# A change to a kernel

A Trainium2 kernel in raw Bass. Each change is traced through the code before it is run; then its result is given, and at the end why.

## The inputs

From the reference program:

~~~python
D_MODEL = 1024
BATCH = 1
SEQ = 256
DEPTH = 2
GRID_W = 64
CTX_LEN = 256
N_MIXERS = 2
EPS = 1e-6
MLA_HEADS = 16
Q_LORA = 512
KV_LORA = 256
QK_NOPE = 64
QK_ROPE = 32
V_HEAD = 64
ROPE_THETA = 10000.0
Q_BLOCK = 128
SSD_EXPAND = 2
SSD_INNER = SSD_EXPAND * D_MODEL
SSD_HEADDIM = 64
SSD_HEADS = SSD_INNER // SSD_HEADDIM
SSD_GROUPS = 4
SSD_STATE = 128
SSD_CONV = 5
SSD_CONV_DIM = SSD_INNER + 2 * SSD_GROUPS * SSD_STATE
SSD_IN_DIM = SSD_INNER + SSD_CONV_DIM + 2 * SSD_HEADS
CHUNK = 128
FFN_HIDDEN = ((8 * D_MODEL // 3 + 255) // 256) * 256
kernel_name = "hybrid_mla_ssd_diffusion_block"
_drawn_inputs = setup_inputs
def setup_inputs(seed: int = 0) -> dict:
    key = jax.random.key(seed)
    ks = jax.random.split(key, 32)
    NA = (DEPTH + 1) // 2
    NB = DEPTH // 2
    f32 = jnp.float32
    nrm = lambda k, shape, s: jax.random.normal(k, shape, f32) * s
    gain = lambda k, shape: 1.0 + 0.02 * jax.random.normal(k, shape, f32)
    dt0 = jnp.exp(jax.random.uniform(ks[22], (NB, 2, SSD_HEADS), f32, math.log(1e-3), math.log(1e-1)))
    return {
        "x": nrm(ks[0], (BATCH, SEQ, D_MODEL), 1.0),
        "c": nrm(ks[1], (BATCH, D_MODEL), 1.0),
        "ctx": nrm(ks[2], (BATCH, CTX_LEN, D_MODEL), 1.0),
        "c_ctx": nrm(ks[3], (D_MODEL,), 1.0),
        "ada_w": nrm(ks[4], (DEPTH, D_MODEL, 6 * D_MODEL), D_MODEL ** -0.5),
        "ada_b": nrm(ks[5], (DEPTH, 6 * D_MODEL), 0.02),
        "norm_mix": gain(ks[6], (DEPTH, D_MODEL)),
        "norm_ffn": gain(ks[7], (DEPTH, D_MODEL)),
        "ffn_w1": nrm(ks[8], (DEPTH, D_MODEL, FFN_HIDDEN), D_MODEL ** -0.5),
        "ffn_w3": nrm(ks[9], (DEPTH, D_MODEL, FFN_HIDDEN), D_MODEL ** -0.5),
        "ffn_w2": nrm(ks[10], (DEPTH, FFN_HIDDEN, D_MODEL), FFN_HIDDEN ** -0.5),
        "mla_w_in": nrm(ks[11], (NA, D_MODEL, Q_LORA + KV_LORA + QK_ROPE), D_MODEL ** -0.5),
        "mla_q_norm": gain(ks[12], (NA, Q_LORA)),
        "mla_w_uq": nrm(ks[13], (NA, Q_LORA, MLA_HEADS * (QK_NOPE + QK_ROPE)), Q_LORA ** -0.5),
        "mla_kv_norm": gain(ks[14], (NA, KV_LORA)),
        "mla_w_ukv": nrm(ks[15], (NA, KV_LORA, MLA_HEADS * (QK_NOPE + V_HEAD)), KV_LORA ** -0.5),
        "mla_w_o": nrm(ks[16], (NA, MLA_HEADS * V_HEAD, D_MODEL), (MLA_HEADS * V_HEAD) ** -0.5),
        "ssd_w_in": nrm(ks[17], (NB, D_MODEL, SSD_IN_DIM), D_MODEL ** -0.5),
        "ssd_conv_w": nrm(ks[18], (NB, SSD_CONV, SSD_CONV_DIM), SSD_CONV ** -0.5),
        "ssd_conv_b": nrm(ks[19], (NB, SSD_CONV_DIM), 0.02),
        "ssd_dt_bias": dt0 + jnp.log(-jnp.expm1(-dt0)),
        "ssd_a_log": jnp.log(jax.random.uniform(ks[20], (NB, 2, SSD_HEADS), f32, 1.0, 16.0)),
        "ssd_d": gain(ks[21], (NB, SSD_HEADS)),
        "ssd_norm": gain(ks[23], (NB, SSD_INNER)),
        "ssd_w_o": nrm(ks[24], (NB, SSD_INNER, D_MODEL), SSD_INNER ** -0.5),
        "final_norm": gain(ks[25], (D_MODEL,)),
    }
def setup_inputs(seed=0):
    import zlib
    import numpy as np
    out = dict(_drawn_inputs(seed))
    spreads = {}
    factors = {'norm_mix': 4.543,
     'norm_ffn': 2.882,
     'mla_q_norm': 8.0,
     'mla_kv_norm': 8.0,
     'ssd_conv_b': 25.156,
     'ssd_d': 64.0,
     'ssd_norm': 36.174,
     'final_norm': 8.308}
    for name, (base, spread) in spreads.items():
        noise = np.random.default_rng([zlib.crc32(name.encode()), seed]).standard_normal(out[name].shape)
        drawn = base * np.exp(spread * noise) if base else spread * noise
        out[name] = __import__('jax').numpy.asarray(drawn.astype(out[name].dtype))
    for name, factor in factors.items():
        out[name] = (out[name] * factor).astype(out[name].dtype)
    return out
~~~

## The kernel

This version passes the check below. Parts that the changes do not touch are left out, as marked.

~~~python
import numpy as np
D = 1024
CTX = 256
LAT = 256
TOK = CTX + LAT
KD = D // 128
HEADS = 16
ROPE = 32
QKD = 96
KQ = 512 // 128
KKV = 256 // 128
HID = 2816
KH = HID // 128
# ... lines 14 to 17 left out
INNER = 2048
KI = INNER // 128
EPS = 1e-6
GRID_W = 64
PAR = {}
# ... lines 23 to 40 left out
SO = ZS + 16
F1 = SO + 2 * KD
# ... lines 43 to 50 left out
RING = 4
# ... lines 52 to 68 left out
NORM_K = [8, 2, 4, 8, 8, 0, 8, 8]
SPLIT = {3: (5, 6, 7), 4: (7,)}
NB = [sum(k for v, k in enumerate(NORM_K[:w]) if v not in SPLIT and v != 2) for w in range(len(NORM_K) + 1)]
DONE = [len([v for v in range(w) if v not in SPLIT]) for w in range(len(NORM_K) + 1)]
# ... lines 73 to 82 left out
ADD1, ADD2, ADD3, ADD4 = 11, 20, 28, 36
# ... lines 84 to 90 left out
def program(nc, a, out):
# ... lines 92 to 96 left out
    MUL, ADD, SUB = ALU.mult, ALU.add, ALU.subtract
    ds = bass.ds
    with ExitStack() as fixed:
        def sb(name, shape, dt=f32, stack=fixed):
            return stack.enter_context(nc.sbuf_tensor(name, shape, dt))
        def sem(name):
            return fixed.enter_context(nc.semaphore(name))
        X = sb("residual", [128, KD, TOK])
        raw = [sb(f"raw{i}", [128, 1024]) for i in range(RING)]
        wh = [sb(f"w_hi{i}", [128, 1024], f32r) for i in range(RING)]
        wl = [sb(f"w_lo{i}", [128, 1024], f32r) for i in range(RING)]
        T = sb("scratch", [128, 8, 512])
# ... lines 109 to 115 left out
        mod = [sb(f"mod{i}", [128, 48, 2]) for i in range(2)]
        gain = [sb(f"gain{i}", [128, 8, 2]) for i in range(4)]
        crow = sb("silu_c_rows", [128, 2, 1024])
        eps_q = sb("eps_q", [128, 1])
        bank = [fixed.enter_context(nc.psum_tensor(f"bank{i}", [128, 512], f32)) for i in range(8)]
# ... lines 121 to 124 left out
        with ExitStack() as ph:
            Hmh, Hml = (sb(f"mla_h_{p}", [128, KD, TOK], f32r, ph) for p in ("hi", "lo"))
# ... lines 127 to 131 left out
            cnh, cnl = (sb(f"c_normed_{p}", [128, KQ + KKV, TOK], f32r, ph) for p in ("hi", "lo"))
# ... lines 133 to 136 left out
            q_root, q_scale, q_neg = (sb(f"q_{p}", [128, 4], f32, ph) for p in ("root", "scale", "neg"))
            probs = sb("probs", [128, 3, 512], f32, ph)
            P2, rtmp = (T[:, 5:8, :], probs), T[:, 4, 0:LAT]
            PT = sb("probs_t", [128, 6, 256], f32, ph)
            mx, nm, ssum, rs_ = (sb(f"softmax_{p}", [128, 4], f32, ph) for p in ("max", "negmax", "sum", "inv"))
            def halves(O, j, u, r):
                return O[64 * u:64 * u + 64, ds(j, 1), :].rearrange("p o (s h t) -> p (o s) h t", s=2, h=2)[:, :, r, :]
        with ExitStack() as ph:
            H0h, H0l = (sb(f"ffn0_h_{p}", [128, KD, TOK], f32r, ph) for p in ("hi", "lo"))
            U0h, U0l = (sb(f"ffn0_hidden_{p}", [128, KH, TOK], f32r, ph) for p in ("hi", "lo"))
            vec_w = [T[:, 4 + 2 * r:6 + 2 * r, :].rearrange("p a n -> p (a n)") for r in range(2)]
            vec_prod = sb("matvec_products", [128, 1024], f32, ph)
        with ExitStack() as ph:
            et = misc
            cbf, cbb = X[:, :, 0:128], X[:, :, 128:256]
            with ExitStack() as ph2:
                H1h, H1l = (sb(f"ssd_h_{p}", [128, KD, TOK], f32r, ph2) for p in ("hi", "lo"))
# ... lines 154 to 157 left out
            with ExitStack() as ph2:
                hf = sb("h_space", [128, 2 * KD, TOK], f32, ph2)
                xs2 = sb("xs", [128, 3, GW], f32, ph2)
                hst = sb("state", [128, 2, 2, GW], f32, ph2)
            with ExitStack() as ph2:
                Hyh, Hyl = (sb(f"y_{p}", [128, KI, LAT], f32r, ph2) for p in ("hi", "lo"))
            sb("ssd_space", [128, 12304], f32, ph)
            with ExitStack() as ph2:
                ysplit = sb("y_split", [128, 4, INNER], f32r, ph2)
            xtok = sb("x_tok", [128, 4, INNER], f32, ph)
            Bt = sb("B_tok", [128, 4, GROUPS, 128], f32, ph)
            CT = sb("C_T", [128, GROUPS, LAT], f32, ph)
            zs = sb("z_gate", [128, KI, LAT], f32, ph)
            dt = sb("dt", [128, 4, 64], f32, ph)
            dtA = sb("dtA", [128, 4, 64], f32, ph)
            w6 = sb("state_w", [128, 6, SH], f32, ph)
            E = sb("decay", [128, GH, 128], f32, ph)
            Y = sb("y_tok", [128, 4, GW], f32, ph)
            def squared(g):
                return crow[:, 0 if g == 0 else 1, :]
            def hyh(k):
                at = GW * (k // 4) + LAT * (k % 2)
                return ysplit[:, k % 4 // 2, at:at + LAT]
            def hyl(k):
                at = GW * (k // 4) + LAT * (k % 2)
                return ysplit[:, 2 + k % 4 // 2, at:at + LAT]
            xsf = (T[:, 0, :], T[:, 1, :], tab[:, TAB["cos"]:NTAB], xs2[:, 0, :], xs2[:, 1, :], xs2[:, 2, :])
            def mask_at(d_):
                return hf[:, 0:KD, 128 * d_:128 * d_ + 128]
# ... lines 187 to 195 stand in the diff
        ones_set, silu_c = sem("ones_set"), sem("silu_c_done")
        ada_first = [sem(f"ada_first{i}") for i in range(ADA0 // 2)]
        ada_used = sem("ada_used")
        crow_in, crow_silu, vec_used, vec_out, vec_bias = (sem(x) for x in ("crow_in", "crow_silu", "vec_used", "vec_out", "vec_bias"))
        vec_in = [sem(f"vec_in{i}") for i in range(2)]
        row_cp, row_tr, mod_ev, mod_done = sem("row_copied"), sem("row_turned"), sem("mod_out"), sem("mod_done")
        sq_ready, sq_used, root, inv = sem("sq_ready"), sem("sq_used"), sem("rms_root"), sem("rms_inv")
        x_sq, gate_sq, gate_acc, sum_done = (sem(x) for x in ("x_squared", "gate_squared", "gate_summed", "sum_done"))
        nx, nodd = sem("over_rms"), sem("normed_odd")
        nv, nhi, nlo = sem("normed"), sem("normed_hi"), sem("normed_lo")
        proj_out = sem("proj_out")
        kr_part, kr_done = sem("kr_part"), sem("kr_done")
        q_nope, q_raw, q_ctx, q_perm, rope_part, q_rope = (sem(x) for x in ("q_nope", "q_raw", "q_ctx", "q_swapped", "rope_part", "q_roped"))
        cq_lo, kr_cp, q_rcp = sem("cq_lo"), sem("kr_copied"), sem("q_rcp")
        k_mm, k_out, v_out, v_mm = sem("k_mm"), sem("k_out"), sem("v_out"), sem("v_mm")
        dt_cp, dt_tr = sem("dt_copied"), sem("dt_turned")
        s_mm, maxed, nmax, exp_done, rcp, p_norm = (sem(x) for x in ("scores_mm", "maxed", "negmax", "exp_done", "sum_inv", "p_norm"))
        pt_mm, pt_out, o_mm, o_hi, o_lo = (sem(x) for x in ("pt_mm", "pt_out", "o_mm", "o_hi_", "o_lo_"))
        added, half_out = sem("added"), sem("half_out")
        h_sq, h_sum, h_root, h_inv, h_nv, h_nx, h_odd, h_hi, h_lo = (sem(x) for x in (
            "half_squared", "half_summed", "half_root", "half_inv", "half_normed", "half_over_rms", "half_odd", "half_hi", "half_lo"))
        silu_done, hid_f, hid_hi, hid_lo = (sem(x) for x in ("silu_done", "hid_f", "hid_hi", "hid_lo"))
        up_zero, conv_up, conv_init, conv_tap, conv_y, conv_tr, conv_ev, bt_cp = (sem(x) for x in (
            "up_zero", "conv_up", "conv_init", "conv_tap", "conv_y", "conv_tr", "conv_ev", "bt_copied"))
        dt_dve, dt_act, cum_mm, cum_exp = (sem(x) for x in ("dt_dve", "dt_act", "cum_mm", "cum_exp"))
        w6_done = sem("state_w_done")
        cb_mm, cb_done = sem("cb_mm"), sem("cb_done")
        xs_f, st_mm = sem("xs_f"), sem("states_mm")
        st_cp, st_dec, st_sum, off_mm = (sem(x) for x in ("st_copied", "st_dec", "st_sum", "off_mm"))
        mk_f, mk_b, dec_mm, dec_exp, gb, gd, wf = (sem(x) for x in (
# ... lines 226 to 231 stand in the diff
        out_done, stored = sem("out_done"), sem("stored")
        block = fixed.enter_context(nc.Block())
        @block.sync
        def _(sp):
            def load(n, s, dst_cols, src):
                if late(n, RING):
                    sp.wait_ge(w_lo, n - RING + 1)
                sp.dma_start(raw[s % RING][:, 0:dst_cols], src).then_inc(raw_loaded[s % RING], 16)
            def one(name, t):
                return a[name][ds(t, 1), :, :].rearrange("o p n -> (o p) n")
# ... lines 242 to 251 left out
            sp.dma_start(X[:, :, :], a["xT"]).then_inc(x_in, 16)
# ... lines 253 to 337 left out
            sp.wait_ge(stored, 16 * KD)
        @block.gpsimd
        def _(pool):
# ... lines 341 to 344 left out
            def accumulate(w, n):
                b = SQ[w]
                pool.wait_ge(sum_done, DONE[w])
                for k in range(1, pooled(w)):
# ... lines 349 to 352 left out
                    nc.gpsimd.tensor_tensor(T[:, ACC[w], 0:n], before, T[:, (b + k) % 2, 0:n], ADD).then_inc(sq_used, 2 if k == 1 else 1)
            def over_rms(w, src, c0, c1):
                pool.wait_ge(inv, DONE[w] + 1)
                for k in range(1, NORM_K[w], 2):
                    if k >= 5:
                        pool.wait_ge(nlo, NB[w] + k - 3)
                    nc.gpsimd.tensor_tensor(T[:, 6 + k // 2 % 2, 0:c1 - c0], src(k), T[:, 5, 0:c1 - c0], MUL).then_inc(nx, 1)
            def over_rms_half(w):
                for h, (_, c0, c1) in enumerate(HALF):
                    b = 2 * (w - 3) + h
                    pool.wait_ge(h_inv, b + 1)
                    for k in range(1, KD, 2):
                        if k >= 5:
                            pool.wait_ge(h_lo, 8 * b + k - 3)
                        nc.gpsimd.tensor_tensor(T[:, 6 + k // 2 % 2, c0:c1], X[:, k, c0:c1], T[:, 5, c0:c1], MUL).then_inc(h_nx, 1)
# ... lines 368 to 382 left out
            pool.wait_ge(hid_lo, KH)
            accumulate(4, TOK)
            over_rms_half(4)
            pool.wait_ge(added, ADD2)
            pool.wait_ge(w_used, BC)
# ... lines 388 to 424 left out
            def add_skip(m):
# ... lines 426 to 429 left out
                nc.gpsimd.tensor_tensor(y, y, T[:, 7, :], ADD).then_inc(yx, 1)
            pool.wait_ge(w_used, ZS)
# ... lines 432 to 444 left out
            for m in range(8):
                skip_x(m)
                if m < 5:
                    weigh_x(m + 3)
                add_skip(m)
                if m < 5:
                    backward(m + 3)
                    mask_forward(m + 3)
                if m in (5, 7):
                    pool.wait_ge(gate_sq, 2 if m == 5 else 3)
                    if m == 7:
                        pool.wait_ge(gate_acc, 1)
                    nc.gpsimd.tensor_tensor(squared(0), squared(0), squared(1), ADD).then_inc(gate_acc, 1)
            accumulate(6, LAT)
            over_rms(6, lambda k: X[:, k, CTX:TOK], CTX, TOK)
            accumulate(7, LAT)
        @block.scalar
        def _(act):
            A = nc.scalar.activation
            def hi(n, s):
                if isinstance(n, int) and n >= NBLK:
                    return
                act.wait_ge(raw_loaded[s % RING], 4 * (n - s % RING) + 16)
                if late(n, RING):
                    act.wait_ge(w_used, n - RING + 1)
                c = COLS[s]
                A(wh[s % RING][:, 0:c], raw[s % RING][:, 0:c], ACT.Copy).then_inc(w_hi, 1)
            def square(w, k, src):
# ... lines 473 to 475 left out
                else:
                    act.wait_ge(sum_done, DONE[w])
                A(T[:, m % 2, 0:src.shape[-1]], src, ACT.Square).then_inc(sq_ready, 1)
            def squares(w, m, q0, c0):
                act.wait_ge(added, q0 + m + 1)
                square(w, m, X[:, m, c0:TOK])
            def rms(w, n, dim):
                act.wait_ge(sum_done, DONE[w] + 1)
                if w >= 1:
                    act.wait_ge(inv, DONE[w])
                A(T[:, 4, 0:n], bank[NORM_BANK[w]][:, 0:n], ACT.Sqrt, bias=eps[:, 0:1], scale=1.0 / dim).then_inc(root, 1)
            def sqrt_table(i):
                A(spare[:, i:i + 1], eps[:, 0:1], ACT.Sqrt)
            def square_half(w, i, m, h, count):
                act.wait_ge(added, count)
                _, c0, c1 = HALF[h]
                A(T[:, SQ_AT[w, m], c0:c1], X[:, m, c0:c1], ACT.Square).then_inc(h_sq, 1)
            def rms_half(w, h):
                _, c0, c1 = HALF[h]
                act.wait_ge(h_sum, 2 * (w - 3) + h + 1)
                A(T[:, 4, c0:c1], bank[6 + h][:, 0:256], ACT.Sqrt, bias=eps[:, 0:1], scale=1.0 / D).then_inc(h_root, 1)
            def his_half(w, h, ks, hdst, gn, shift):
                m, c0, c1 = HALF[h]
                b = 2 * (w - 3) + h
                for k in ks:
                    if k % 2 == 0:
                        act.wait_ge(h_nv, 4 * b + k // 2 + 1)
                        A(hdst[:, k, c0:c1], T[:, 2 + k // 2 % 2, c0:c1], ACT.Identity, bias=shift(k, m)).then_inc(h_hi, 1)
                    else:
                        act.wait_ge(h_nx, 4 * b + k // 2 + 1)
                        v = T[:, 6 + k // 2 % 2, c0:c1]
                        A(v, v, ACT.Identity, bias=shift(k, m), scale=gn(k, m)).then_inc(h_odd, 1)
                        act.wait_ge(h_odd, 4 * b + k // 2 + 1)
                        A(hdst[:, k, c0:c1], v, ACT.Copy).then_inc(h_hi, 1)
# ... lines 510 to 527 left out
            def his(w, groups, hdst, shift, ks=None):
                t0 = groups[0][1]
                for k in ks or range(NORM_K[w]):
                    act.wait_ge(nv, NB[w] + k + 1)
# ... lines 532 to 538 left out
            def his_shared(w, groups, hdst, gn, shift):
                t0, t1 = groups[0][1], groups[-1][2]
                for k in range(NORM_K[w]):
                    if k % 2 == 0:
                        act.wait_ge(nv, NB[w] + k + 2)
                        for m, c0, c1 in groups:
                            v = T[:, 2 + k // 2 % 2, c0 - t0:c1 - t0]
                            if shift is None:
                                ins = A(hdst(k, c0, c1), v, ACT.Copy)
                            else:
                                ins = A(hdst(k, c0, c1), v, ACT.Identity, bias=shift(k, m))
                    else:
                        act.wait_ge(nx, ODD[w] + k // 2 + 1)
                        for m, c0, c1 in groups:
                            v = T[:, 6 + k // 2 % 2, c0 - t0:c1 - t0]
                            if shift is None:
                                ins = A(v, v, ACT.Copy, scale=gn(k, m))
                            else:
                                ins = A(v, v, ACT.Identity, bias=shift(k, m), scale=gn(k, m))
                        ins.then_inc(nodd, 1)
                        act.wait_ge(nodd, ODD[w] + k // 2 + 1)
                        ins = A(hdst(k, t0, t1), T[:, 6 + k // 2 % 2, 0:t1 - t0], ACT.Copy)
                    ins.then_inc(nhi, 1)
            act.wait_ge(par_in, 16)
            act.wait_ge(ones_set, 1)
            A(scm[:, :, 0:2].rearrange("p k s -> p s k"), par[:, 0:16].rearrange("p (s k) -> p s k", s=2), ACT.Silu).then_inc(silu_c, 1)
# ... lines 565 to 567 left out
            for k in range(KD):
                A(T[:, k, :], X[:, k, :], ACT.Square).then_inc(x_sq, 1)
# ... lines 570 to 577 left out
            A(crow[:, :, :], crow[:, :, :], ACT.Silu).then_inc(crow_silu, 1)
            whole = [(0, 0, TOK)]
            for t in range(7):
                act.wait_ge(w_used, IN + t + 1)
                if t == 2:
                    A(kf[64:96, 0, :], bank[0][64:96, :], ACT.Copy).then_inc(proj_out, 1)
                elif t < 2:
                    square(1, t, bank[t % 2][:, :])
                    A(cq[:, t, :], bank[t % 2][:, :], ACT.Copy).then_inc(proj_out, 1)
                else:
                    k = t - 3
                    square(2, k, bank[t % 2][:, :])
                    A(cnh[:, KKV + k, :], bank[t % 2][:, :], ACT.Copy, scale=par[:, PAR["q_norm"] + k:PAR["q_norm"] + k + 1]).then_inc(proj_out, 1)
# ... lines 591 to 595 left out
                if t == 5:
                    for b in range(1, 4):
                        A(kf[64:96, b, :], kf[64:96, 0, :], ACT.Copy).then_inc(kr_cp, 1)
            for g in range(8):
                if g < 7:
                    act.wait_ge(v_mm, g + 1)
                else:
                    act.wait_ge(w_used, VB + 2)
                A(v[:, g // 2, 512 * (g % 2):512 * (g % 2) + 512], bank[2 + g % 4][:, :], ACT.Copy).then_inc(v_out, 1)
# ... lines 605 to 645 left out
            def exps(i, p):
# ... lines 647 to 656 left out
                else:
                    for t in range(2):
                        act.wait_ge(nmax, 4 * i + t + 3)
                        A(P[:, 2, 256 * t:256 * t + 256], bank[4][:, 256 * t:256 * t + 256], ACT.Exp,
                          bias=nm[:, 2 + t:3 + t], scale=q_scale[:, t:t + 1], accum_out=ssum[:, 2 + t:3 + t]).then_inc(exp_done, 1)
# ... lines 662 to 703 left out
            def hidden(j, g, u, nt, U, n, s):
                act.wait_ge(w_used, n + 1)
                if late(g, 2):
                    act.wait_ge(hid_f, g - 1)
                A(T[:, u, 0:nt], bank[2 + 2 * u][:, 0:nt], ACT.Silu).then_inc(silu_done, 1)
                hi(n + 4, s + 4)
                hi(n + 5, s + 5)
                act.wait_ge(hid_f, g + 1)
                A(U[:, ds(j, 1), :].rearrange("p o t -> p (o t)"), T[:, 2 + u, 0:nt], ACT.Copy).then_inc(hid_hi, 1)
# ... lines 713 to 725 left out
            def conv(t, n, s, u, kind):
                seg = slice(1, 2) if kind == "C" else slice(0, 2)
                o = bank[2 + t if kind == "B" and t >= 2 else u]
                act.wait_ge(w_used, n + 1)
                if late(t, 2):
                    act.wait_ge(conv_tap, 4 * t - 4)
                if kind == "C":
                    A(up[:, u, 1, 2:258], o[:, 256:512], ACT.Copy).then_inc(conv_up, 1)
                else:
                    A(up[:, u, :, 2:258], o[:, :].rearrange("p (s t) -> p s t", s=2), ACT.Copy).then_inc(conv_up, 1)
                act.wait_ge(conv_up, t + 1)
                acc = T[:, u, :].rearrange("p (s t) -> p s t", s=2)[:, seg, :]
                A(acc, up[:, u, seg, 0:256], ACT.Identity, bias=par[:, ds(PAR["conv_b"] + t, 1)],
                  scale=par[:, ds(PAR["conv_w"] + 5 * t, 1)]).then_inc(conv_init, 1)
# ... lines 740 to 745 left out
                if kind == "C":
                    A(CT[:, t - 4:t - 3, :], acc, ACT.Silu).then_inc(conv_y, 1)
                    return
                y = T[:, 2 + u, :].rearrange("p (s t) -> p s t", s=2)[:, seg, :]
                A(y, acc, ACT.Silu).then_inc(conv_y, 1)
                if kind == "B":
                    act.wait_ge(conv_y, t + 1)
                    A(BT[:, t, :], T[:, 2 + u, 256:512], ACT.Copy).then_inc(bt_cp, 1)
            for t in range(8):
                conv(t, BC + t, BC + t, t % 2, "BC"[t // 4])
            act.wait_ge(w_used, DT + 1)
            A(dtT[:, :], bank[4][0:64, :], ACT.Copy).then_inc(dt_cp, 1)
# ... lines 758 to 761 left out
            A(V_[:, 2, :], V_[:, 1, :], ACT.Exp, scale=-1.0).then_inc(dt_act, 1)
# ... lines 763 to 773 left out
            def z_out(t):
                act.wait_ge(w_used, ZS + t + 1)
                A(zs[:, t, :], bank[z_bank(t)][:, 0:LAT], ACT.Copy).then_inc(z_cp, 1)
                hi(ZS + t + 4, ZS + t + 4)
            def z_silu(g):
                act.wait_ge(z_cp, 4 * g + 4)
                z = zs[:, 4 * g:4 * g + 4, :]
                A(z, z, ACT.Silu).then_inc(z_done, 1)
# ... lines 782 to 789 left out
            def start_state(e):
# ... lines 791 to 793 left out
                A(hst[:, e % 2, 0, :], bank[0][:, :], ACT.Copy).then_inc(st_cp, 1)
# ... lines 795 to 805 left out
            def gated_his(g):
                act.wait_ge(yt_done, 2 * g + 2)
                act.wait_ge(xs_f, 6 * g + 6)
                for k in range(4 * g, 4 * g + 4):
                    A(hyh(k), zs[:, k, :], ACT.Copy, scale=par[:, PAR["ssd_norm"] + k:PAR["ssd_norm"] + k + 1]).then_inc(hy_hi, 1)
# ... lines 811 to 823 left out
            for m in range(8):
# ... lines 825 to 833 left out
                else:
                    hi(SO + 2 * m - 8, SO + 2 * m - 8)
                    hi(SO + 2 * m - 7, SO + 2 * m - 7)
                if m < 5:
                    mask_backward(m + 3)
                if m in (1, 3, 5):
                    z_silu((m + 1) // 2)
            sqrt_table(3)
            gated_his(3)
            square_gated(3)
# ... lines 844 to 850 stand in the diff
                    n = SO + 12 + (1, 2, 4, 5).index(m)
                    hi(n, n)
                if m == 6:
                    hi(SO + 16, SO + 16)
# ... lines 855 to 867 stand in the diff
                    hi(G1 + 3 * m + r + RING, G1 + 3 * m + r + RING)
                squares(7, m, ADD3, CTX)
            rms(7, LAT, D)
        @block.vector
        def _(dve):
            V = nc.vector
            def lo(n, s):
                if isinstance(n, int) and n >= NBLK:
                    return
                dve.wait_ge(w_hi, n + 1)
                c = COLS[s]
                V.tensor_tensor(wl[s % RING][:, 0:c], raw[s % RING][:, 0:c], wh[s % RING][:, 0:c].bitcast(f32), SUB).then_inc(w_lo, 1)
            def inverse_root(w, n):
                dve.wait_ge(root, DONE[w] + 1)
                V.reciprocal(T[:, 5, 0:n], T[:, 4, 0:n]).then_inc(inv, 1)
            def norm(w, src, nk, groups, gn, hdst, ldst, shift, between=lambda k: None):
                b = NB[w]
                t0, t1 = groups[0][1], groups[-1][2]
                if w:
                    inverse_root(w, t1 - t0)
                dve.wait_ge(inv, DONE[w] + 1)
                shared = w in SHARED
                slot = (lambda k: 2 + k // 2 % 2) if shared else (lambda k: 2 + k % 2)
                def value(k):
                    if k >= (4 if shared else 2):
                        dve.wait_ge(nlo, b + k - (3 if shared else 1))
                    for m, c0, c1 in groups:
                        ins = V.scalar_tensor_tensor(T[:, slot(k), c0 - t0:c1 - t0], src(k, c0, c1), gn(k, m),
                                                     T[:, 5, c0 - t0:c1 - t0], MUL, MUL)
                    ins.then_inc(nv, 2 if shared else 1)
                def low(k):
                    dve.wait_ge(nhi, b + k + 1)
                    if shared and k % 2:
                        V.tensor_tensor(ldst(k, t0, t1), T[:, 6 + k // 2 % 2, 0:t1 - t0], hdst(k, t0, t1).bitcast(f32), SUB).then_inc(nlo, 1)
                        return
                    for m, c0, c1 in groups:
                        v, h = T[:, slot(k), c0 - t0:c1 - t0], hdst(k, c0, c1).bitcast(f32)
                        if shift is None:
                            ins = V.tensor_tensor(ldst(k, c0, c1), v, h, SUB)
                        else:
                            ins = V.scalar_tensor_tensor(ldst(k, c0, c1), v, shift(k, m), h, ADD, SUB)
                    ins.then_inc(nlo, 1)
                if shared:
                    value(0)
                    for k in range(0, nk, 2):
                        if k + 2 < nk:
                            value(k + 2)
                        low(k)
                        low(k + 1)
                    return
                between(-1)
                value(0)
                for k in range(1, nk):
                    between(k - 1)
                    value(k)
                    low(k - 1)
                between(nk - 1)
                low(nk - 1)
# ... lines 926 to 930 left out
            def ada_out(g, layer, it):
                dve.wait_ge(row_tr, g + 1)
                V.tensor_tensor(mod[layer][:, ds(4 * it, 4), :], bank[7][:, 256:384].rearrange("p (m c) -> p m c", c=32)[:, :, 0:2],
                                par[:, ds(PAR["ada_b"] + 48 * layer + 4 * it, 4)].unsqueeze(2).to_broadcast([128, 4, 2]), ADD).then_inc(mod_ev, 1)
# ... lines 935 to 943 left out
            def bias(layer, t0, t1, vectors):
                dve.wait_ge(vec_used, vectors)
                ab = par[:, PAR["ada_b"] + 48 * layer + t0:PAR["ada_b"] + 48 * layer + t1]
                V.tensor_tensor(mod[layer][:, t0:t1, :], mod[layer][:, t0:t1, :],
                                ab.unsqueeze(2).to_broadcast([128, t1 - t0, 2]), ADD).then_inc(vec_bias, 1)
            def gains(which, layer, chunk, name, ready, groups, k):
                dve.wait_ge(ready, groups)
                g = par[:, PAR[name] + 8 * layer:PAR[name] + 8 * layer + 8]
                V.scalar_tensor_tensor(gain[which][:, :, :], mod[layer][:, 8 * chunk:8 * chunk + 8, :], 1.0,
                                       g.unsqueeze(2).to_broadcast([128, 8, 2]), ADD, MUL).then_inc(mod_done, 1)
# ... lines 954 to 972 left out
            for t in range(7):
                if t >= 3:
                    k = t - 3
                    dve.wait_ge(proj_out, t + 1)
                    V.scalar_tensor_tensor(cnl[:, KKV + k, :], bank[t % 2][:, :], par[:, PAR["q_norm"] + k:PAR["q_norm"] + k + 1],
                                           cnh[:, KKV + k, :].bitcast(f32), MUL, SUB).then_inc(cq_lo, 1)
                lo(IN + t + RING, IN + t + RING)
                if t == 2:
                    dve.wait_ge(inputs_in, 32)
                    dve.wait_ge(proj_out, 3)
                    V.tensor_tensor(rtmp[64:96, :], bank[0][96:128, CTX:TOK], tab[96:128, TAB["sin"]:TAB["sin"] + LAT], MUL).then_inc(kr_part, 1)
                    V.tensor_tensor(kf[64:96, 0, CTX:TOK], kf[64:96, 0, CTX:TOK], tab[64:96, TAB["cos"]:TAB["cos"] + LAT], MUL).then_inc(kr_part, 1)
                    dve.wait_ge(kr_part, 2)
                    V.tensor_tensor(kf[64:96, 0, CTX:TOK], kf[64:96, 0, CTX:TOK], rtmp[64:96, :], ADD).then_inc(kr_done, 1)
# ... lines 987 to 994 left out
            for v in range(len(VEC_IN), VEC_HEADS):
                if v == VEC_HEADS - 1:
                    dve.wait_ge(root, DONE[2] + 1)
                    V.reciprocal(q_scale[:, :], q_root[:, :]).then_inc(inv, 1)
                    dve.wait_ge(inv, DONE[2] + 1)
# ... lines 1000 to 1004 left out
            def rotate(g, b):
# ... lines 1006 to 1009 left out
                V.tensor_tensor(rope_c[:, :], qr[:, CTX:TOK], tabv("cos", LAT), MUL).then_inc(rope_part, 1)
# ... lines 1011 to 1149 left out
            def hidden(j, g, u, nt, Uh, Ul, n, s):
                lo(n + 4, s + 4)
                dve.wait_ge(w_used, n + 2)
                dve.wait_ge(silu_done, g + 1)
                if late(g, 2):
                    dve.wait_ge(hid_lo, g - 1)
                V.tensor_tensor(T[:, 2 + u, 0:nt], bank[3 + 2 * u][:, 0:nt], T[:, u, 0:nt], MUL).then_inc(hid_f, 1)
                lo(n + 5, s + 5)
                dve.wait_ge(hid_hi, g + 1)
                V.tensor_tensor(Ul[:, ds(j, 1), :].rearrange("p o t -> p (o t)"), T[:, 2 + u, 0:nt],
                                Uh[:, ds(j, 1), :].rearrange("p o t -> p (o t)").bitcast(f32), SUB).then_inc(hid_lo, 1)
# ... lines 1161 to 1216 left out
            V.tensor_scalar(V_[:, 3, :], V_[:, 2, :], 1.0, None, ADD).then_inc(dt_dve, 1)
            dve.wait_ge(dt_dve, 3)
            V.tensor_scalar(V_[:, 5, :], V_[:, 3, :], -1.0, None, ADD).then_inc(dt_dve, 1)
# ... lines 1220 to 1222 left out
            V.tensor_tensor(V_[:, 5, :], V_[:, 5, :], V_[:, 1, :], ADD).then_inc(dt_dve, 1)
# ... lines 1224 to 1226 left out
            V.tensor_tensor(V_[:, 4, :], V_[:, 4, :], V_[:, 1, :], ADD).then_inc(dt_dve, 1)
# ... lines 1228 to 1234 left out
            V.scalar_tensor_tensor(dt[:, :, :].rearrange("p t h -> p (t h)"), V_[:, 0, :], 0.0, V_[:, 4, :], ALU.max, ADD).then_inc(dt_dve, 1)
# ... lines 1236 to 1259 left out
            def states(e):
# ... lines 1261 to 1270 left out
                V.tensor_tensor(hst[:, e % 2, 1, :], T[:, 6, :], bank[1][:, :], ADD).then_inc(st_sum, 1)
            def carried(e):
                g, d_ = divmod(e, 2)
                for z in range(2):
# ... lines 1275 to 1282 left out
                    else:
# ... lines 1284 to 1288 left out
                        V.tensor_tensor(y, y, T[:, 6, :], ADD).then_inc(y_off, 1)
# ... lines 1290 to 1305 left out
            def add_diagonal(m):
# ... lines 1307 to 1310 left out
                V.tensor_tensor(y, y, bank[4][:, :], ADD).then_inc(y_done, 1)
# ... lines 1312 to 1317 left out
            def gated_los(g):
                for k in range(4 * g, 4 * g + 4):
                    dve.wait_ge(hy_hi, k + 1)
                    V.scalar_tensor_tensor(hyl(k), zs[:, k, :], par[:, PAR["ssd_norm"] + k:PAR["ssd_norm"] + k + 1],
                                           hyh(k).bitcast(f32), MUL, SUB).then_inc(hy_lo, 1)
            def scale_add(m):
                dve.wait_ge(w_used, SO + (5 + m if m < 4 else 2 * m + 2))
                V.tensor_tensor(T[:, 2 + m % 2, 0:LAT], bank[SO_BANK[m]][:, 0:LAT], T[:, 5, 0:LAT], MUL).then_inc(so_scaled, 1)
                dve.wait_ge(so_scaled, m + 1)
                V.scalar_tensor_tensor(X[:, m, CTX:TOK], T[:, 2 + m % 2, 0:LAT], mod[1][:, 16 + m, 0:1],
                                       X[:, m, CTX:TOK], MUL, ADD).then_inc(added, 1)
# ... lines 1329 to 1347 left out
                lo(ZS + 7 + 2 * m, ZS + 7 + 2 * m)
                if m in (2, 4, 6):
                    gated_los(m // 2 - 1)
                gate(m)
                if m < 6:
                    carried(m + 2)
            lo(SO + 6, SO + 6)
            gated_los(3)
            for n in range(7, 12):
                lo(SO + n, SO + n)
# ... lines 1358 to 1365 stand in the diff
                    lo(SO + 16, SO + 16)
# ... lines 1367 to 1379 stand in the diff
                add(G1 + 3 * m + 3, m, m % 2, 1, 5, xlat)
                lo(G1 + 3 * m + 2 + RING, G1 + 3 * m + 2 + RING)
            dve.wait_ge(added, ADD4)
            dve.wait_ge(root, DONE[7] + 1)
            V.reciprocal(T[:, 5, 0:LAT], T[:, 4, 0:LAT]).then_inc(inv, 1)
            dve.wait_ge(inv, DONE[7] + 1)
            for k in range(KD):
                V.scalar_tensor_tensor(yout[:, k, :], X[:, k, CTX:TOK], par[:, PAR["final"] + k:PAR["final"] + k + 1],
                                       T[:, 5, 0:LAT], MUL, MUL).then_inc(out_done, 1)
        @block.tensor
        def _(pe):
            mm = nc.tensor.matmul
            def three(o, lh, ll, rh, rl, first, final):
                mm(o, lh, rl, start=first, stop=False)
                mm(o, lh, rh, start=False, stop=False)
                return mm(o, ll, rh, start=False, stop=final)
            def tile(n, s, o, h, l, k0, nk, first, final):
                pe.wait_ge(w_lo, n + 1)
                for k in range(nk):
                    w = slice(128 * k, 128 * k + 128)
                    last = three(o, wh[s % RING][:, w], wl[s % RING][:, w], h(k0 + k), l(k0 + k),
                                 first and k == 0, final and k == nk - 1)
                return last
            def pair(n, outs, h, l, nk, per, base):
                pe.wait_ge(w_lo, n + 2 * per)
                for k in range(nk):
                    pe.wait_ge(nlo, base + k + 1)
                    r, w = divmod(k, 8)
                    w = slice(128 * w, 128 * w + 128)
                    for i, o in enumerate(outs):
                        sl = (n + per * i + r) % RING
                        last = three(o, wh[sl][:, w], wl[sl][:, w], h(k), l(k), k == 0, k == nk - 1)
                        if k == nk - 1 and i == 0:
                            last.then_inc(w_used, per)
                last.then_inc(w_used, per)
# ... lines 1415 to 1435 left out
            def half_pair(w, n, outs, hh_, hl_, h):
                _, c0, c1 = HALF[h]
                pe.wait_ge(w_lo, n + 2)
                for k in range(KD):
                    pe.wait_ge(h_lo, 8 * (2 * (w - 3) + h) + k + 1)
                    ws = slice(128 * k, 128 * k + 128)
                    for i, o in enumerate(outs):
                        sl = (n + i) % RING
                        last = three(o[:, c0:c1], wh[sl][:, ws], wl[sl][:, ws], hh_[:, k, c0:c1], hl_[:, k, c0:c1], k == 0, k == KD - 1)
                        if h and k == KD - 1:
                            last.then_inc(w_used, 1)
            def four_halves(w, n, outs, hh_, hl_):
                half_pair(w, n, outs[0:2], hh_, hl_, 0)
                half_sum(w, 1)
                if w == 3:
                    pe.wait_ge(added, 10)
# ... lines 1452 to 1454 left out
            def norm_sum(w, n):
                b, K = SQ[w], NORM_K[w]
                pe.wait_ge(root, DONE[w])
                pe.wait_ge(sq_used, b + K - 1 - USED[w])
                mm(bank[NORM_BANK[w]][:, 0:n], ones[:, :], T[:, ACC[w], 0:n], start=True, stop=False)
                pe.wait_ge(sq_ready, b + K)
                mm(bank[NORM_BANK[w]][:, 0:n], ones[:, :], T[:, (b + K - 1) % 2, 0:n], start=False, stop=True).then_inc(sum_done, 1)
# ... lines 1462 to 1483 left out
            for t in range(1, 7):
# ... lines 1485 to 1492 left out
                if t >= 2:
                    tile(IN + t, IN + t, bank[t % 2][:, :], lambda k: Hmh[:, k, :], lambda k: Hml[:, k, :], 0, 8,
                         True, True).then_inc(w_used, 1)
# ... lines 1496 to 1501 left out
            pe.wait_ge(w_lo, VB + 2)
            pe.wait_ge(nlo, NB[2])
            for g in range(8):
# ... lines 1505 to 1507 left out
                for k in range(KKV):
                    sl = (VB + k) % RING
                    last = three(bank[2 + g % 4][:, :], cnh[:, k, tk], cnl[:, k, tk], wh[sl][:, c], wl[sl][:, c], k == 0, k == KKV - 1)
                    if g == 7:
                        last.then_inc(w_used, 1)
                if g < 7:
                    last.then_inc(v_mm, 1)
                if g == 0:
                    b = SQ[2]
                    pe.wait_ge(root, DONE[2])
# ... lines 1518 to 1653 left out
            def ffn(j, g, u, nt, h, l, n, s, kwait):
                if kwait is not None:
                    for b, count in ((silu_done, g - 1), (hid_f, g - 1)):
                        if g >= 2:
                            pe.wait_ge(b, count)
                    pair(n, (bank[2 + 2 * u][:, 0:nt], bank[3 + 2 * u][:, 0:nt]), h, l, KD, 1, kwait)
                    return
                if late(g, 2):
                    pe.wait_ge(silu_done, g - 1)
                tile(n, s, bank[2 + 2 * u][:, 0:nt], h, l, 0, 8, True, True).then_inc(w_used, 1)
                if late(g, 2):
                    pe.wait_ge(hid_f, g - 1)
                tile(n + 1, s + 1, bank[3 + 2 * u][:, 0:nt], h, l, 0, 8, True, True).then_inc(w_used, 1)
# ... lines 1667 to 1714 left out
            last.then_inc(w_used, 1)
# ... lines 1716 to 1748 left out
            def z_tile(t):
                if t >= 2:
                    pe.wait_ge(z_cp, t - 1 if t < 4 else t)
                tile(ZS + t, ZS + t, bank[z_bank(t)][:, 0:LAT], lambda k: H1h[:, k, CTX:TOK],
                     lambda k: H1l[:, k, CTX:TOK], 0, 8, True, True).then_inc(w_used, 1)
# ... lines 1754 to 1800 left out
            def out_part(n, m, w0, k0, nk, first, final):
                pe.wait_ge(w_lo, SO + n + 1)
                sl = (SO + n) % RING
                for k in range(nk):
                    pe.wait_ge(hy_lo, k0 + k + 1)
                    w = slice(128 * (w0 + k), 128 * (w0 + k) + 128)
                    last = three(bank[SO_BANK[m]][:, 0:LAT], wh[sl][:, w], wl[sl][:, w], hyh(k0 + k), hyl(k0 + k),
                                 first and k == 0, final and k == nk - 1)
                if w0 + nk == 8:
                    last.then_inc(w_used, 1)
            def out_tile(n):
                m, r = SO_ORDER[n]
                if r == 0:
                    ready = {0: (st_sum, 8), 1: (st_sum, 8), 2: (off_rd, 16), 3: (off_rd, 16), 4: (z_cp, 16),
                             5: (dec_exp, 16), 6: (yt_done, 8), 7: (added, ADD2 + 1)}[m]
# ... lines 1816 to 1846 left out
                    out_part(4 + m, m, w0, 8 + w0, 4, False, final)
            pe.wait_ge(dec_exp, 16)
            pe.wait_ge(root, DONE[5])
            pe.wait_ge(gate_acc, 2)
            for g in (0, 3):
                if g:
                    pe.wait_ge(gate_sq, GROUPS)
                for f in range(4):
                    last = mm(bank[6][:, 0:LAT], ones[:, :], squared(g)[:, 256 * f:256 * f + 256],
                              start=g + f == 0, stop=g + f == 6)
# ... lines 1857 to 1869 stand in the diff
            norm_sum(7, LAT)
def tiles(w, cols=128):
    k, m = w.shape
    return np.ascontiguousarray(w.reshape(k // 128, 128, m // cols, cols).transpose(2, 1, 0, 3).reshape(m // cols, 128, -1))
def columns(v):
    return v.reshape(-1, 128).T
def swap_halves():
    return np.concatenate([np.arange(8, 16), np.arange(0, 8), np.arange(24, 32), np.arange(16, 24)])
def shape_tables():
    i = np.arange(128)
# ... lines 1880 to 1884 left out
    inv = (10000.0 ** (-np.arange(8, dtype=np.float32) * 2.0 / 16)).astype(np.float32)
    for axis, pos in ((0, tok // GRID_W), (1, tok % GRID_W)):
        ang = (pos.astype(np.float32)[None, :] * inv[:, None]).astype(np.float32)
# ... lines 1888 to 1894 left out
def lay_out(i):
    o = {}
    o["xT"] = np.concatenate([i["ctx"][0], i["x"][0]], axis=0).T.reshape(KD, 128, TOK).transpose(1, 0, 2)
# ... lines 1898 to 1947 left out
~~~

## The check

Each version is built for the chip and then run in the instruction-level simulator with its race detector on. The run must end, and the outputs must be finite and agree with the reference within bounds. A version can fail by a data race, a semaphore race, a deadlock, NaN or inf, wrong values, a read of memory that it has not written, or a refusal by the build. The simulator fills memory that was never written with NaN and refuses most reads of bytes that still belong to an earlier tile. The race detector takes semaphore waits and drains, with what follows from them, as order. Queue order serves between TensorE's matmuls and transposes, except in the row-tile case below; on another engine it does not order a compute instruction's write after an earlier compute instruction's read, whatever the distance. It also counts as data races, when nothing orders them, two engines on one PSUM bank and 32-partition quadrant, reads included; two matmuls from different row tiles of one tiling mode into one bank and quadrant; and two Pool instructions in which different Q7 cores both read or both write the same 16 partitions, the cores being counted from each operand's start partition. A wait on an engine's compute instruction covers its earlier compute instructions. Most reads of SBUF or PSUM bytes last written under another tensor's name are refused, padding included.

## Change 1, to the kernel above

~~~diff
--- before.py
+++ after.py
@@ -187,9 +187,10 @@
             def weights_at(u):
                 return hf[:, KD:2 * KD, 128 * u:128 * u + 128]
         with ExitStack() as ph:
-            H2h, H2l = (sb(f"ffn1_h_{p}", [128, KD, LAT], f32r, ph) for p in ("hi", "lo"))
+            H2h, H2l = (sb(f"ffn1_h_{p}", [128, KD, LAT + 2], f32r, ph) for p in ("hi", "lo"))
             U1h, U1l = (sb(f"ffn1_hidden_{p}", [128, KH, LAT], f32r, ph) for p in ("hi", "lo"))
             yout = sb("y_out", [128, KD, LAT], f32, ph)
+            shift_out = sb("shift_out", [128, 2, 2], f32, ph)
         raw_loaded = [sem(f"raw_loaded{i}") for i in range(RING)]
         w_hi, w_lo, w_used = sem("w_hi"), sem("w_lo"), sem("w_used")
         par_in, x_in, inputs_in = sem("par_in"), sem("x_in"), sem("inputs_in")
@@ -226,6 +227,7 @@
             "masked_forward", "masked_backward", "dec_mm", "dec_exp", "g_backward", "g_done", "w_f32"))
         z_cp, z_done = sem("z_copied"), sem("z_done")
         hy_hi, hy_lo, so_scaled = sem("gated_hi"), sem("gated_lo"), sem("out_scaled")
+        h2_hi, h2_lo, f1_scaled, f3_scaled = sem("gained_hi"), sem("gained_lo"), sem("first_scaled"), sem("third_scaled")
         off_rd, y_off = sem("off_read"), sem("y_off_done")
         dg_mm, dx, yx, y_done, yt_mm, yt_done = (sem(x) for x in (
             "diag_mm", "dx", "y_dx", "y_done", "yt_mm", "yt_done"))
@@ -844,7 +846,12 @@
             for n in range(8, 12):
                 hi(SO + n, SO + n)
             rms(5, LAT, INNER)
-            xlat = [(0, CTX, TOK)]
+            act.wait_ge(hy_lo, KI)
+            A(H2h[:, :, LAT:LAT + 2], mod[1][:, 24:32, :], ACT.Copy).then_inc(h2_hi, 1)
+            def gained_hi(m):
+                act.wait_ge(added, ADD2 + m + 1)
+                A(H2h[:, m, 0:LAT], X[:, m, CTX:TOK], ACT.Copy, scale=gain[3][:, m, 0:1]).then_inc(h2_hi, 1)
+            gained_hi(0)
             squares(6, 0, ADD2, CTX)
             for m in range(1, 8):
                 if m in (1, 2, 4, 5):
@@ -855,13 +862,21 @@
                     hi(SO + 17, SO + 17)
                 if m == 7:
                     hi(SO + 18, SO + 18)
+                gained_hi(m)
                 squares(6, m, ADD2, CTX)
             hi(SO + 19, SO + 19)
             rms(6, LAT, D)
-            his_shared(6, xlat, lambda k, c0, c1: H2h[:, k, :], lambda k, m: gain[3][:, k, m:m + 1], lambda k, m: mod[1][:, 24 + k, m:m + 1])
+            def hidden_scaled(j, g, u, n, s):
+                hi(n + 4, s + 4)
+                act.wait_ge(f1_scaled, 2 * j + 2)
+                act.wait_ge(hid_f, g - 1)
+                A(T[:, u, 0:LAT], T[:, 6 + u, 0:LAT], ACT.Silu, bias=shift_out[:, u, 0:1]).then_inc(silu_done, 1)
+                hi(n + 5, s + 5)
+                act.wait_ge(hid_f, g + 1)
+                A(U1h[:, ds(j, 1), :].rearrange("p o t -> p (o t)"), T[:, 2 + u, 0:LAT], ACT.Copy).then_inc(hid_hi, 1)
             with act.Fori(0, KH // 2) as i:
                 for u in range(2):
-                    hidden(2 * i + u, KH + 2 * i + u, u, LAT, U1h, F1 + 4 * i + 2 * u, F1 + 2 * u)
+                    hidden_scaled(2 * i + u, KH + 2 * i + u, u, F1 + 4 * i + 2 * u, F1 + 2 * u)
             sqrt_table(4)
             for m in range(8):
                 for r in range(3):
@@ -1358,8 +1373,16 @@
             inverse_root(5, LAT)
             dve.wait_ge(inv, DONE[5] + 1)
             xlat = [(0, CTX, TOK)]
+            dve.wait_ge(h2_hi, 1)
+            V.tensor_tensor(H2l[:, :, LAT:LAT + 2], mod[1][:, 24:32, :], H2h[:, :, LAT:LAT + 2].bitcast(f32), SUB).then_inc(h2_lo, 1)
+            def gained_lo(m):
+                dve.wait_ge(h2_hi, m + 2)
+                V.scalar_tensor_tensor(H2l[:, m, 0:LAT], X[:, m, CTX:TOK], gain[3][:, m, 0:1], H2h[:, m, 0:LAT].bitcast(f32),
+                                       MUL, SUB).then_inc(h2_lo, 1)
             for m in range(8):
                 scale_add(m)
+                if m:
+                    gained_lo(m - 1)
                 if m in (1, 2, 3, 4):
                     lo(SO + 11 + m, SO + 11 + m)
                 if m == 5:
@@ -1367,13 +1390,30 @@
                     lo(SO + 17, SO + 17)
                 if m == 6:
                     lo(SO + 18, SO + 18)
+            gained_lo(7)
             lo(SO + 19, SO + 19)
-            dve.wait_ge(added, ADD3)
-            norm(6, lambda k, c0, c1: X[:, k, c0:c1], 8, xlat, lambda k, m: gain[3][:, k, m:m + 1],
-                 lambda k, c0, c1: H2h[:, k, :], lambda k, c0, c1: H2l[:, k, :], lambda k, m: mod[1][:, 24 + k, m:m + 1])
+            inverse_root(6, LAT)
+            dve.wait_ge(inv, DONE[6] + 1)
+            def hidden_scaled(j, g, u, n, s):
+                dve.wait_ge(w_used, n + 1)
+                dve.wait_ge(silu_done, g - 1)
+                V.tensor_tensor(T[:, 6 + u, 0:LAT], bank[2 + 2 * u][:, 0:LAT], T[:, 5, 0:LAT], MUL).then_inc(f1_scaled, 1)
+                V.tensor_copy(shift_out[:, u, 0:1], bank[2 + 2 * u][:, LAT:LAT + 1]).then_inc(f1_scaled, 1)
+                lo(n + 4, s + 4)
+                dve.wait_ge(w_used, n + 2)
+                dve.wait_ge(hid_lo, g - 1)
+                V.tensor_tensor(T[:, 2 + u, 0:LAT], bank[3 + 2 * u][:, 0:LAT], T[:, 5, 0:LAT], MUL).then_inc(f3_scaled, 1)
+                V.tensor_copy(shift_out[:, u, 1:2], bank[3 + 2 * u][:, LAT:LAT + 1]).then_inc(f3_scaled, 1)
+                lo(n + 5, s + 5)
+                dve.wait_ge(f3_scaled, 2 * j + 2)
+                dve.wait_ge(silu_done, g + 1)
+                V.scalar_tensor_tensor(T[:, 2 + u, 0:LAT], T[:, 2 + u, 0:LAT], shift_out[:, u, 1:2], T[:, u, 0:LAT], ADD, MUL).then_inc(hid_f, 1)
+                dve.wait_ge(hid_hi, g + 1)
+                V.tensor_tensor(U1l[:, ds(j, 1), :].rearrange("p o t -> p (o t)"), T[:, 2 + u, 0:LAT],
+                                U1h[:, ds(j, 1), :].rearrange("p o t -> p (o t)").bitcast(f32), SUB).then_inc(hid_lo, 1)
             with dve.Fori(0, KH // 2) as i:
                 for u in range(2):
-                    hidden(2 * i + u, KH + 2 * i + u, u, LAT, U1h, U1l, F1 + 4 * i + 2 * u, F1 + 2 * u)
+                    hidden_scaled(2 * i + u, KH + 2 * i + u, u, F1 + 4 * i + 2 * u, F1 + 2 * u)
             for m in range(8):
                 lo(G1 + 3 * m + RING, G1 + 3 * m + RING)
                 lo(G1 + 3 * m + 1 + RING, G1 + 3 * m + 1 + RING)
@@ -1857,13 +1897,25 @@
             last.then_inc(sum_done, 1)
             for n in range(8, 16):
                 out_tile(n)
-            norm_sum(6, LAT)
-            h2 = (lambda k: H2h[:, k, :]), (lambda k: H2l[:, k, :])
+            def gained_tile(n, s, o, first):
+                pe.wait_ge(w_lo, n + 1)
+                for k in range(KD):
+                    if first:
+                        pe.wait_ge(h2_lo, k + 2)
+                    w = slice(128 * k, 128 * k + 128)
+                    last = three(o[:, 0:LAT + 2], wh[s % RING][:, w], wl[s % RING][:, w], H2h[:, k, :], H2l[:, k, :], k == 0, k == KD - 1)
+                last.then_inc(w_used, 1)
             for j in range(2):
-                ffn(j, KH + j, j, LAT, *h2, F1 + 2 * j, F1 + 2 * j, NB[6] if j == 0 else None)
+                gained_tile(F1 + 2 * j, F1 + 2 * j, bank[2 + 2 * j], j == 0)
+                if j == 0:
+                    norm_sum(6, LAT)
+                gained_tile(F1 + 2 * j + 1, F1 + 2 * j + 1, bank[3 + 2 * j], False)
             with pe.Fori(1, KH // 2) as i:
                 for u in range(2):
-                    ffn(2 * i + u, KH + 2 * i + u, u, LAT, *h2, F1 + 4 * i + 2 * u, F1 + 2 * u, None)
+                    pe.wait_ge(f1_scaled, 4 * i + 2 * u - 2)
+                    gained_tile(F1 + 4 * i + 2 * u, F1 + 2 * u, bank[2 + 2 * u], False)
+                    pe.wait_ge(f3_scaled, 4 * i + 2 * u - 2)
+                    gained_tile(F1 + 4 * i + 2 * u + 1, F1 + 2 * u + 1, bank[3 + 2 * u], False)
             pe.wait_ge(hid_lo, 2 * KH)
             for m in range(8):
                 w2(ADD3, m, G1 + 3 * m, LAT, lambda k: U1h[:, k, :], lambda k: U1l[:, k, :])
~~~

### Trace

1. Hunks in order.
   - Allocation: `H2h`, `H2l` grow to `[128, 8, 258]`; `shift_out` `[128,2,2]` is new.
   - Semaphores: `h2_hi`, `h2_lo`, `f1_scaled`, `f3_scaled`.
   - Scalar: `xlat` goes; shift columns 256:258 and `gained_hi(m)` write `H2h`; `his_shared(6, ...)` goes; `hidden_scaled` reads `T[:, 6+u]` and `shift_out`.
   - Vector: `H2l` columns and `gained_lo(m)`; `norm(6, ...)` is replaced by `inverse_root(6, LAT)`; `hidden_scaled` writes `T[:, 6+u]`, `T[:, 2+u]` and `shift_out`, and reads banks 2 to 5.
   - Tensor: `gained_tile` into banks 2 to 5 with N = 258, and `norm_sum(6, LAT)` moves behind the first tile.
   - Pool: no hunk at all.

2. Space and overlay. `H2h` and `H2l` grow by 64 bytes each per partition and `shift_out` adds 16, so the growth is small. `H2h` plus `H2l` is 2 * 8 * 258 * 4 = 16512 bytes from the base of the phase, which covers `hf[:, 0:KD, :]` (16384 bytes) and 128 bytes of the weights half. The first new write waits `act.wait_ge(hy_lo, KI)`. `gated_los(3)` produces the last of these after `hy_hi` 16, and `gated_his(3)` waits `yt_done` 8. The transposes come from the finished `y`, which follows the diagonal matmuls that read `hf`. The chain carries the order, though some of its lines, `gate` and the matmul lines among them, are left out.

3. First writers of the new bytes. `H2h` columns 256:258 come from `mod[1][:, 24:32, :]` with `h2_hi` 1. `H2l` columns wait `h2_hi` 1 and give `h2_lo` 1. `gained_hi(m)` raises `h2_hi` to m + 2, and `gained_lo(m)` waits exactly m + 2 and raises `h2_lo` to m + 2. The tile waits `h2_lo >= k + 2`: k = 0 needs 2, which covers columns and chunk 0; k = 7 needs 9, which is the final count. Every byte of the 258 columns is written under its own name.

4. Operand legality. N = 258 fp32 is 1032 bytes, inside one 2 KiB bank. `A(..., ACT.Copy, scale=gain[3][:, m, 0:1])` takes a per-partition scale. Each vector instruction in `hidden_scaled` has at most one PSUM tensor input, `bank[..]` beside `T[:, 5]`. Nothing here is refused.

5. Loop counts on `f1_scaled` and `f3_scaled`. Each trip adds 2 to each. With j = 0, ScalarE waits `f1_scaled` 2, and vector waits `f3_scaled` 2. For i = 1, u = 0 (j = 2), PE waits `f1_scaled` 2, so trip 0 has left bank 2; for i = 1, u = 1 it waits 4. At i = 10, u = 1 (j = 21) the wait is 40, which trip 19 gives. The counts agree.

6. Banks at the start of the tile. Does bank 2 still hold an out-projection result? `gained_tile(F1, F1, bank[2], True)` starts its k = 0 matmul on `h2_lo` 2. `gained_lo(0)` runs after `scale_add(1)`, while `scale_add(2)` to `scale_add(7)` still have to read `bank[SO_BANK[m]]`. Formerly the first tile waited on `norm(6)`, which followed `added` ADD3. `SO_BANK` is left out, so a conflict on bank 2 stays open rather than found. It would be a data race if any m from 2 upward sits there.

7. The removed block and its waits. `norm(6)` was the writer of `nlo` for w = 6, and `his_shared(6)` was the waiter on `nx`. Who else used them? Pool still ends with `accumulate(6, LAT)`, then `over_rms(6, lambda k: X[:, k, CTX:TOK], CTX, TOK)`, then `accumulate(7, LAT)`, and no hunk touches it.

8. Run `over_rms(6)` by hand. It waits `inv, DONE[6] + 1`, which the new `inverse_root(6, LAT)` does give. At k = 1 it writes `T[:, 6 + 0, 0:256]`. At k = 3, 3 // 2 % 2 = 1, so it writes `T[:, 7, 0:256]`. Neither needs any further wait, as `if k >= 5` is false.

9. Meanwhile vector, past the same `inv`, waits `w_used` n + 1 and `silu_done` g - 1, then writes `T[:, 6 + u, 0:LAT]`: slot 6 for j = 0 and slot 7 for j = 1. Is Pool ordered before this? Pool raises only `nx`, and the printed reader of `nx` for w = 6, `his_shared(6)`, is gone; `hidden_scaled` has no wait on it. `w_used` comes from PE, whose tile waits on `w_lo` and `h2_lo`, never on this Pool write. Is vector ordered before Pool? Pool waited only on `inv`, which precedes the vector write. So both directions are open: two engines write the same 1024 bytes per partition of `T[:, 6]`, and again of `T[:, 7]`. ScalarE's Silu read of `T[:, 6+u]` is unordered with the Pool write too. The Trainium skill's overview says engines run in parallel and synchronize only through semaphores, so nothing else supplies the order.

10. Pool goes on. At k = 5 it waits `nlo, NB[6] + 2`. NB[6] sums 8 + 2 + 0 with w = 2, 3 and 4 excluded, so 10, and the wait is for 12. The printed `nlo` increments are those of `norm`; 0 and 1 give 10, as `pe.wait_ge(nlo, NB[2])` agrees. The eight from w = 6 are removed. Pool therefore stops at k = 5, `accumulate(7, LAT)` never runs, and `norm_sum(7, LAT)` waits on `sq_used` for ever. That hang bites only at the tail, after all of FFN 1 and its down projection.

11. Other places, briefly. `norm_sum(6)` between tiles uses `NORM_BANK[6]`, a left-out constant. `T[:, 4]` and `T[:, 5]`: `rms(7)` rewrites `T[:, 4]` after `inv` 6, and `T[:, 5]` is rewritten only at norm 7 by vector itself, behind a wait chain through `added` ADD4.

12. Weighing. Two faults are certain: the unordered Pool and vector writes to `T[:, 6]` and `T[:, 7]` at the first FFN 1 trips, and the Pool stall at `nlo` 12 that starves norm 7. The race is met first in the run, because the FFN loop needs nothing from Pool and reaches slot 6 at j = 0, while the hang shows only when all else has finished. A possible bank 2 conflict would be a race as well, and earlier still. The forecast is a data race on the scratch slots 6 and 7, from the `over_rms(6)` call left in Pool.

Verdict before the run: it fails with a data race (chance of passing: 3 in 100).

### Result

The version failed with a data race.

~~~text
RaceCondition: Single-core race (core 0)
WRITE(scratch) without proper synchronization with prior op WRITE(scratch) which is Pool instruction #158, but this WRITE is only synchronized with Pool instructions through #157.
Prior Instruction I-1013 :  PL TensorTensor wait:S[rms_inv]>=5 out=[dt.float32@scratch_set+3072:[[4096, 128], [1, 256]]] in=[dt.float32@residual_set+768:[[4096, 128], [1, 256]], dt.float32@scratch_set+2560:[[4096, 128], [1, 256]]] op=AluOpType.mult  update:S[over_rms]++1
Current Instruction I-4978 : DVE TensorTensor wait:S[silu_done]>=R[DVE_tmp_4975] out=[dt.float32@scratch_set+3072:[[4096, 128], [1, 256]]] in=[dt.float32@bank2_set:[[512, 128], [1, 256]], dt.float32@scratch_set+2560:[[4096, 128], [1, 256]]] op=AluOpType.mult  update:S[first_scaled]++1
  Fi
~~~

## Trying a fix

Steps 7 to 9 found it. Pool instruction #158, I-1013, is the k = 1 write of `over_rms(6, ...)`, with `rms_inv` at 5. DVE's `f1_scaled` write, I-4978, covers it only through #157. That call's products now have no reader. Deleting it also cures step 10.

~~~diff
--- before.py
+++ after.py
@@ -459,5 +459,4 @@
                     nc.gpsimd.tensor_tensor(squared(0), squared(0), squared(1), ADD).then_inc(gate_acc, 1)
             accumulate(6, LAT)
-            over_rms(6, lambda k: X[:, k, CTX:TOK], CTX, TOK)
             accumulate(7, LAT)
         @block.scalar
~~~

Pool goes from `accumulate(6, LAT)` to `accumulate(7, LAT)`, so nothing writes slots 6 and 7 beside the FFN loop, and the `nlo` wait for 12 is gone. The Pool reads before `accumulate(6, LAT)` lie behind `gate_acc` 2, on which PE waits, and those of `accumulate(6, LAT)` behind `sq_used`, on which `norm_sum(6, LAT)` waits. Later FFN trips and the final norm are newly reached; their counts agree. Bank 2 rests on a left-out constant, though the run got past the first tile. Passing is likely. Chance of passing: 84 in 100.

The patched version passed the check.

The pass confirms that no unordered write is left on slots 6 and 7 and that Pool no longer stalls; the patched version was not run on a chip. Deleting the stale call cures the fault and gives up nothing of the change. The forecast's "nothing writes slots 6 and 7 beside the FFN loop" is partly a guess, since `accumulate(7, LAT)` writes `T[:, ACC[w], 0:n]` and `ACC` is left out. No other place needs mending.

## Why change 1 failed

The rule is the message's: writes of the same bytes by two engines need an order, which the check takes from semaphore waits and drains. The Trainium skill's overview adds that unsynced concurrent access to the same memory is a real hazard. In the base kernel `his_shared` waited on `nx` before it raised `nhi`, vector's `low(k)` waited on `nhi`, and the FFN followed `nlo`. The change removed those waits and kept the Pool call.

On a chip a late Pool write could replace the scaled value before Silu reads it (not run).

The trace in hindsight. Steps 7 to 9 decided it.

Step 11's "after `inv` 6" is wrong as a count: `rms(7, LAT, D)` waits `inv` at DONE[7], which is 5, the count that `inverse_root(6, LAT)` gives.

Step 12 is false in saying that the FFN loop needs nothing from Pool. Vector enters it past `inv` 5, which follows `norm_sum(6, LAT)`, and that waits on `sq_used` from Pool's `accumulate(6, LAT)`. It needs nothing from `over_rms(6, ...)`, which comes later in Pool's program.

Step 10's stall recounts right, though no run met it: the race came first, and the patched version lacks the wait. Its claim, repeated in step 12, that the hang shows only after the down projection is doubtful: `squares(7, m, ADD3, CTX)` alternates two slots that Pool's `accumulate(7, LAT)` has to read, so ScalarE would likely stall at m = 2, inside that loop (the wait lines of `square` are left out).

Step 6's bank doubt rested on the left-out `SO_BANK`; the patched version keeps those lines, so the simulator's detector found no conflict there. The step is also false in saying that the tile starts on `h2_lo` 2 with `scale_add(2)` to `scale_add(7)` still to come: `gained_tile` first waits `pe.wait_ge(w_lo, n + 1)`, which is SO + 17, given by `lo(SO + 16, SO + 16)` at m == 5 behind `scale_add(5)`. Only m = 6 and 7 could still be unread, so "any m from 2 upward" is too wide.

To carry over. When a norm split across engines is replaced on some of them, search every other engine's program for its remaining calls, and check both the scratch slots they still write and the semaphores they still wait on.
